# A change to a kernel

A Trainium2 kernel in Tile for eight cores. Each change is traced through the code before it is run; then its result is given, and at the end why.

## The inputs

From the reference program:

~~~python
D_MODEL = 2048
BATCH = 1
SEQ = 256
DEPTH = 2
CHUNK = 64
Q_BLOCK = 128
EPS = 1e-6
M_HEADS = 4
M_DQK = 128
M_DV = 256
F_HEADS = 8
F_DH = 128
G_HEADS = 4
G_DK = 256
G_DV = 512
G_RANK = 16
G_TAU = 16.0
D_FF = 5632
CONV_W = 3
N_EVEN = (DEPTH + 1) // 2
N_ODD = DEPTH // 2
EVEN_SIZES = (M_HEADS * M_DQK, M_HEADS * M_DQK, M_HEADS * M_DV, M_HEADS * M_DV, 2 * M_HEADS,
              F_HEADS * F_DH, F_HEADS * F_DH, F_HEADS * F_DH, F_HEADS)
EVEN_IN = sum(EVEN_SIZES)
EVEN_OUT = M_HEADS * M_DV + F_HEADS * F_DH
ODD_SIZES = (G_HEADS * G_DK, G_HEADS * G_DK, G_HEADS * G_DV, G_HEADS * G_DV, G_RANK)
ODD_IN = sum(ODD_SIZES)
ODD_OUT = G_HEADS * G_DV
kernel_name = "hybrid_mlstm_fox_gla_convffn_block"
~~~

The reference program's inputs, by name, type and shape, before any split over the cores:

~~~text
x: bfloat16 [1, 256, 2048]
c: bfloat16 [1, 2048]
ada_w: bfloat16 [2, 2048, 12288]
ada_b: bfloat16 [2, 12288]
norm_w: bfloat16 [2, 4, 2048]
even_in_w: bfloat16 [1, 2048, 6160]
m_gate_b: bfloat16 [1, 8]
m_norm_w: bfloat16 [1, 1024]
fox_f_b: bfloat16 [1, 8]
even_out_w: bfloat16 [1, 2048, 2048]
odd_in_w: bfloat16 [1, 2048, 6160]
gla_a_w2: bfloat16 [1, 16, 1024]
gla_a_b: bfloat16 [1, 1024]
gla_norm_w: bfloat16 [1, 2048]
odd_out_w: bfloat16 [1, 2048, 2048]
ffn_in_w: bfloat16 [2, 2048, 11264]
ffn_conv_w: bfloat16 [2, 3, 1, 11264]
ffn_conv_b: bfloat16 [2, 11264]
ffn_out_w: bfloat16 [2, 5632, 2048]
~~~

## The kernel

This version passes the check below. Parts that the changes do not touch are left out, as marked.

~~~python
from contextlib import ExitStack
import concourse.bass as bass
from concourse import mybir
BF = mybir.dt.bfloat16
F32 = mybir.dt.float32
I32 = mybir.dt.int32
AF = mybir.ActivationFunctionType
ALU = mybir.AluOpType
AX = mybir.AxisListType
ET = mybir.EngineType
GROUPS = [list(range(8))]
EPS = 1e-6
P = 128
TB = 128
NT = 16
# ... lines 16 to 18 left out
BIG = 1.0e30
MMT = 1.06
def input_shard_spec():
    return {}
class Order:
    def __init__(self):
# ... lines 25 to 32 stand in the diff
        while self.gens:
            g = min(self.gens, key=lambda s: (max(s[1], self.free[s[3]]), s[2], s[1]))
            self.now = max(g[1], self.free[g[3]])
# ... lines 36 to 40 left out
            cost, lat, prio = step[:3]
            if cost and g[3]:
                self.free[g[3]] = self.now + cost
            g[1] = self.now + cost + lat
            g[2] = prio
# ... lines 46 to 50 left out
def build(tc, nc, ins, outs):
    pid = nc.partition_id()
    q4 = pid % 4
    role = pid // 4
    hd = pid // 2
    od = Order()
    ready = set()
    st = ExitStack()
    with st:
        cst = st.enter_context(tc.sbuf_pool(name="cst", bufs=1))
        ring_w = st.enter_context(tc.sbuf_pool(name="ring_w", bufs=RING_W))
        ring_v = st.enter_context(tc.sbuf_pool(name="ring_v", bufs=RING_V))
        act = st.enter_context(tc.sbuf_pool(name="act", bufs=2))
        wk = st.enter_context(tc.sbuf_pool(name="wk", bufs=2))
        ps_mm = st.enter_context(tc.psum_pool(name="psmm", bufs=2))
        ps_yo = st.enter_context(tc.psum_pool(name="psyo", bufs=2))
        ps_at = st.enter_context(tc.psum_pool(name="psat", bufs=2))
        ps_st = st.enter_context(tc.psum_pool(name="psst", bufs=1))
        ps_ad = st.enter_context(tc.psum_pool(name="psad", bufs=1))
        V, S, T, G = nc.vector, nc.scalar, nc.tensor, nc.gpsimd
# ... lines 71 to 79 left out
        def load(dst, src, us):
            np = 4 if us > 2.0 else 2 if us > 1.3 else 1
            n = dst.shape[1] // np
            for p in range(np):
                sl = slice(p * n, (p + 1) * n)
# ... lines 85 to 105 left out
        def wait_for(*chunks):
            t = max(c[1] for c in chunks)
            return max(0.0, t - od.now)
# ... lines 109 to 139 left out
        def load_rest():
            nonlocal w_ea, w_eb, w_ec, w_v, w_eo, w_a0b, w_fi, w_a0c, w_fo, w_a1a, w_a1b, w_ga, w_oq, w_ok, w_ov, w_or, w_oo
            w_ea = [chunk([P, 8, 256], cols(ew, q4 * 256 + role * 1032 + 2048, 256, r), "wea") for r in half_rows]
            w_eb = chunk([P, 16, P], cols(ew, q4 * 128 * (role + 1) + role * 4104, P), "web", 2.9)
# ... lines 144 to 168 left out
            w_oq = ocols(hd * 256)
            w_ok = ocols(hd * 256 + 1024)
            w_ov = ocols(pid * 256 + 2048)
            w_or = ocols(pid * 256 + 4096)
            w_oo = [chunk([P, 2048], ins["odd_out_w"][0, bass.ds(pid * 256 + s * P, P), :], "woo") for s in range(2)]
# ... lines 174 to 180 left out
        one_f = cst.tile([P, P], F32, name="one_f")
        V.memset(one_f[:], 1.0)
        ident_f = cst.tile([P, P], F32, name="ident_f")
        upper = cst.tile([P, P], F32, name="upper")
# ... lines 185 to 188 left out
        maskd = cst.tile([P, P], F32, name="maskd")
        tri(maskd[:], zero_f[:], False, NEG)
# ... lines 191 to 193 left out
        V.tensor_scalar(nupper[:], upper[:], -1.0, None, ALU.mult)
# ... lines 195 to 201 left out
        for hf in range(2):
            nc.gpsimd.dma_start(out=xo[hf][:], in_=ins["x"][0, bass.ds(pid * NT + hf * TB, NT), :])
        mgb = cst.tile([P, 8], BF, name="mgb")
        nc.gpsimd.dma_start(out=mgb[:], in_=ins["m_gate_b"][0:1, :].to_broadcast([P, 8]))
        ffb = cst.tile([P, 8], BF, name="ffb")
        nc.gpsimd.dma_start(out=ffb[:], in_=ins["fox_f_b"][0:1, :].to_broadcast([P, 8]))
        srow = cst.tile([6, P], BF, name="srow")
        nc.gpsimd.dma_start(out=srow[0:2, :], in_=ins["m_norm_w"][0, bass.ds(q4 * 256, 256)].rearrange("(s p) -> s p", p=P))
        nc.gpsimd.dma_start(out=srow[2:4, :], in_=ins["gla_norm_w"][0, bass.ds(pid * 256, 256)].rearrange("(s p) -> s p", p=P))
        nc.gpsimd.dma_start(out=srow[4:6, :], in_=ins["gla_a_b"][0, bass.ds(hd * 256, 256)].rearrange("(s p) -> s p", p=P))
# ... lines 212 to 225 left out
        ml, fx, nml, nhml, floor, fxq, mlq = [rl[:, i:i + 1] for i in range(7)]
        V.tensor_copy(ml, rtab[:, bass.ds(pid, 1)])
        V.tensor_scalar(fx, ml, -1.0, 1.0, ALU.mult, ALU.add)
        V.tensor_scalar(nml, ml, -1.0, None, ALU.mult)
        V.tensor_scalar(nhml, ml, -0.5, None, ALU.mult)
        V.tensor_scalar(floor, fx, NEG, None, ALU.mult)
        V.tensor_scalar(fxq, fx, QS, None, ALU.mult)
        V.tensor_scalar(mlq, ml, QS, None, ALU.mult)
# ... lines 234 to 239 stand in the diff
                n = cc.remote_dma_broadcast_einops(dst, src, remote_sem=recv, repeat=pattern)
                cc.wait_inc(recv, n, acquire=[dst])
        def alltoall(dst, src, stream):
            with tc.collective(replica_groups=GROUPS, shared_outs=[dst], sems=1, stream=stream) as cc:
                (recv,) = cc.sems
# ... lines 245 to 259 stand in the diff
            t = wk.tile([P, n], F32, tag="rs_t", name="rs_t")
            for _ in range(2):
                V.scalar_tensor_tensor(t[:], y[:], -0.5, y[:], ALU.mult, ALU.mult)
# ... lines 263 to 265 left out
                V.scalar_tensor_tensor(y[:], t[:], 1.5, y[:], ALU.add, ALU.mult)
# ... lines 267 to 269 left out
        S.activation(e[:], crow[:], AF.Exp, scale=-1.0)
        V.tensor_scalar(e[:], e[:], BIG, None, ALU.min)
        S.activation(e[:], e[:], AF.Ln, bias=1.0)
        S.activation(e[:], e[:], AF.Exp, scale=-1.0)
# ... lines 274 to 278 left out
        def prep_x(hf):
# ... lines 280 to 283 left out
            S.activation(r[:], ss[:], AF.Ln, bias=epsc[:], scale=1.0 / 2048)
            S.activation(r[:], r[:], AF.Exp, scale=-0.5)
# ... lines 286 to 290 left out
        def prep_x2(hf):
            xn = xns[hf]
            xt = act.tile([P, 16, TB], BF, tag="A", name="xt")
            for g in range(2):
                pt = ptile([P, 8, TB], BF)
                for j in range(8):
                    T.transpose(pt[:, j, :], xn[:, (8 * g + j) * P:(8 * g + j + 1) * P], ident[:])
                if g == 0:
                    V.tensor_copy(xt[:, 8 * g:8 * g + 8, :], pt[:])
                else:
                    S.copy(xt[:, 8 * g:8 * g + 8, :], pt[:])
            xh[hf] = xt
        def prep_own(hf):
            m = cst.tile([P, 16, NT], F32, name="xm%d" % hf)
            pt = ptile([P, 16, NT], BF)
# ... lines 306 to 309 left out
        def gemv(parts, ntile, name):
            pa = ps_ad.tile([P, 16], F32, tag="ad", name="pad_" + name)
# ... lines 312 to 347 left out
        M = {}
        prm = cst.tile([P, 6], F32, name="prm")
        weff = cst.tile([P, 2], F32, name="weff")
        gbias = cst.tile([P, 2], F32, name="gbias")
# ... lines 352 to 367 left out
        def params_b():
            pt = ptile([P, 6], BF)
            T.transpose(pt[:], srow[:], ident[0:6, 0:6])
            V.tensor_copy(prm[:], pt[:])
            V.tensor_scalar(weff[:], prm[:, 0:2], -1.0, ml, ALU.add, ALU.mult)
            V.tensor_scalar(weff[:], weff[:], 1.0, None, ALU.add)
# ... lines 374 to 390 left out
        BULK = "bulk"
# ... lines 392 to 397 left out
        def outproj(ws, ys, hf, mid=None):
            src = act.tile([P, 8, 16, NT], BF, tag="A", name="a2as")
            pos = []
            def group(g):
                po = ptile([P, 4, TB], F32, ps_yo, "yo")
                for jj in range(4):
                    f = 4 * g + jj
                    for i, (w, y) in enumerate(zip(ws, ys)):
                        T.matmul(po[:, jj, :], lhsT=w[0][:, f * P:(f + 1) * P], rhs=y, start=(i == 0), stop=(i == len(ws) - 1))
                pos.append(po[:].rearrange("p j (s t) -> p s j t", t=NT))
                return 4 * len(ws) * 0.067
            def drain(g, rr):
# ... lines 410 to 412 left out
                else:
                    V.tensor_tensor(dst, pos[g], rr[:].rearrange("p (s t) -> p s t", t=NT).unsqueeze(2).to_broadcast([P, 8, 4, NT]), ALU.mult)
            rr = None
            if mid:
                yield group(0), 0, 0
                yield group(1), 0, 0
                rr = yield from mid
# ... lines 420 to 432 left out
            yield 0, 4.2 + (0.7 if mid else 0.0) + (1.0 if od.now < 150 else 0.0), 0
            return rcv
        def bc_t(col):
            return col.unsqueeze(2).to_broadcast([P, 16, NT])
        def bc_j(row):
            return row.unsqueeze(1).to_broadcast([P, 16, NT])
        def sumsq(sq):
            pss = ptile([P, NT], F32, ps_st, "st")
            for j in range(16):
                T.matmul(pss[:], lhsT=m2048[:], rhs=sq[:, j, :], start=(j == 0), stop=(j == 15))
            return pss
# ... lines 444 to 449 stand in the diff
            y = py[:].rearrange("p (j t) -> p j t", t=NT)
            sq = wk.tile([P, 16, NT], BF, name="sq")
            S.activation(sq[:], y, AF.Square)
            yg = wk.tile([P, 16, NT], F32, tag="M", name="yg")
# ... lines 454 to 459 stand in the diff
            yield 0.34, 0.13, 0, "dve"
            if last:
                fb = wk.tile([P, 16, NT], BF, tag="sq", name="fb")
                V.tensor_tensor(fb[:], xm[hf][:], yg[:], ALU.add)
                yield 0.34, 0.2, 0
                return fb
            V.tensor_tensor(xm[hf][:], xm[hf][:], yg[:], ALU.add)
            yield 0.34, 0.13, 0, "dve"
        def renorm(hf, a, sh, fast):
            while a not in M:
                yield 0, 0.3, 0
            sq = wk.tile([P, 16, NT], BF, name="sq")
            S.activation(sq[:], xm[hf][:], AF.Square)
# ... lines 473 to 478 stand in the diff
            yield 0.34, 0.13, 0, "dve"
            hs = act.tile([P, 16, NT], BF, name="hs")
            V.tensor_tensor(hs[:], xa[:], bc_t(M[sh]), ALU.add)
            hr = act.tile([P, 8, 16, NT], BF, tag="B", name="hr")
            allgather(hr[:].rearrange("p r j t -> p r (j t)"), hs[:].rearrange("p j t -> p (j t)"), "R p f -> S p R f", "h%d" % hf)
            yield 0.34, 4.0, BULK
            return hr
        def rhs_g(t):
            return [t[:, :, j, :] for j in range(16)]
        kT = cst.tile([P, 2, 256], BF, name="kT")
        vtok = cst.tile([P, 2, 256], BF, name="vtok")
        bm = [cst.tile([P, 2, TB], F32, name="bmA"), cst.tile([P, 2, 256], F32, name="bmB")]
        lf = cst.tile([P, 2, 2], F32, name="lf")
# ... lines 492 to 608 stand in the diff
            rr = wk.tile([P, TB], F32, name="rr")
            S.activation(rr[:], pn[:], AF.Ln, bias=epsc[:])
            S.activation(rr[:], rr[:], AF.Exp, scale=nhml)
# ... lines 612 to 618 left out
        for i in range(2):
            V.memset(ats[i][:], 0.0)
        abg = prm[:, 4:6]
# ... lines 622 to 705 stand in the diff
                             start=(t == 0), stop=(t == 1), tile_position=(0, 64 * u))
# ... lines 707 to 731 stand in the diff
                    for t in range(2):
                        T.matmul(po[:, s, :], lhsT=Sb[:, t, s * P:(s + 1) * P], rhs=x3[:, t, :], start=False, stop=(t == 1))
# ... lines 734 to 747 stand in the diff
            sn = wk.tile([1, TB], F32, tag="tmp", name="ssn")
            V.tensor_copy(sn[:], pn[:])
# ... lines 750 to 756 stand in the diff
                S.activation(rr[:], pq[:], AF.Ln, bias=epsc[:])
# ... lines 758 to 764 stand in the diff
        mTs = [cst.tile([P, 6, TB], BF, name="mT%d" % i) for i in range(2)]
        for i in range(2):
            V.memset(mTs[i][64:128, 5, :], 0.0)
        def activate(l, hf, c, pu, done):
            t0 = hf * TB
            mT = mTs[hf]
            D = "dve"
            def u(k, i):
# ... lines 773 to 778 stand in the diff
                g = wk.tile([P, TB], F32, tag="cvg", name="cvg")
                S.activation(g[:], pu[:, 1, :], AF.Identity, scale=w(kg, 2), bias=w(kg, 3))
                a = wk.tile([P, TB], F32, tag="cva", name="cva")
                S.activation(a[:], pu[:, 0, :], AF.Identity, scale=w(ka, 2), bias=w(ka, 3))
                yield 0, 1.1, 0.9, D
                V.scalar_tensor_tensor(g[:], u(kg, 1), w(kg, 1), g[:], ALU.mult, ALU.add)
                yield 0.26, 0, 0.9, D
                V.scalar_tensor_tensor(a[:], u(ka, 1), w(ka, 1), a[:], ALU.mult, ALU.add)
                yield 0.26, 0, 0.9, D
                V.scalar_tensor_tensor(g[:], u(kg, 0), w(kg, 0), g[:], ALU.mult, ALU.add)
                ge = wk.tile([P, TB], BF, name="ge")
                S.activation(ge[:], g[:], AF.Gelu_apprx_tanh)
                yield 0.26, 0, 0.9, D
                av = wk.tile([P, TB], BF, name="av")
                V.scalar_tensor_tensor(av[:], u(ka, 0), w(ka, 0), a[:], ALU.mult, ALU.add)
                yield 0.26, 0.5, 0.9, D
                V.tensor_tensor(mT[:, c, :], av[:], ge[:], ALU.mult)
                yield 0.14, 0, 0.9, D
            else:
                S.copy(uu[:, 10, t0 + 2:t0 + 2 + TB], pu[:, 0, :])
                a = wk.tile([P, TB], F32, tag="cva", name="cva")
                S.activation(a[:], pu[:, 0, :], AF.Identity, scale=w(10, 2), bias=w(10, 3))
                yield 0, 0.8, 0.9, D
                V.scalar_tensor_tensor(a[:], u(10, 1), w(10, 1), a[:], ALU.mult, ALU.add)
                yield 0.26, 0.13, 0.9, D
                V.scalar_tensor_tensor(a[:], u(10, 0), w(10, 0), a[:], ALU.mult, ALU.add)
# ... lines 805 to 808 left out
                yield 0.26, 0.6, 0.9, D
                V.tensor_tensor(mT[0:64, 5, :], a[0:64, :], ge[0:64, :], ALU.mult)
                yield 0.2, 0, 0.9, D
            done.add(c)
        def ffn(l, hf, hr):
            rhs = rhs_g(hr)
            wi = w_fi[l]
            done = set()
            if hf == 0:
                S.preload_act_table_set("gelu_apprx_tanh_and_others")
            for c in range(6):
                g = c // 3
# ... lines 821 to 827 stand in the diff
                        if part == 0:
                            yield MMT, 0, BULK
                else:
                    for j in range(16):
                        for part in range(2):
                            o = 64 * part
                            T.matmul(mmv(pu[o:o + 64, 0, :], rhs[j]), lhsT=wi[1][j // 8][part][0][:, j % 8, 256:320], rhs=rhs[j],
                                     start=(j == 0), stop=(j == 15), tile_position=(0, o))
                od.add(activate(l, hf, c, pu, done), od.now + MMT + 0.1, 0.9, None)
                yield MMT, 0, BULK
            while len(done) < 6:
                yield 0, 0.2, 0.8
            w = wait_for(*w_fo[l])
            yield 0, max(0.3, w), 0.8
# ... lines 842 to 847 stand in the diff
                    T.transpose(pt[:, j, :], fb[:, 8 * g + j, :], ident[:])
                evac(fs[:, 1024 * g:1024 * g + 1024], pt[:].rearrange("p a b -> p (a b)"))
            fo = act.tile([P, 2048], BF, tag="C", name="fo")
# ... lines 851 to 854 left out
        def half(hf):
            stage[0] = "E%d" % hf
            h = act.tile([P, 16, TB], BF, tag="B", name="h0")
            for j in range(16):
                if j % 3 != 2:
                    V.tensor_scalar(h[:, j, :], xh[hf][:, j, :], M["a_m0"][:, j:j + 1], M["sh_m0"][:, j:j + 1], ALU.mult, ALU.add)
                else:
                    S.activation(h[:, j, :], xh[hf][:, j, :], AF.Identity, bias=M["sh_m0"][:, j:j + 1], scale=M["a_m0"][:, j:j + 1])
            yield 0, 3.0, 1.0
            def named(gen, name):
                while True:
# ... lines 866 to 870 left out
                    if v[2] is BULK:
# ... lines 872 to 874 left out
            y, mid = yield from named(even(hf, h_wrap(h)), "E%d" % hf)
            ready.add("E%d" % hf)
            rc = yield from named(outproj(w_eo, [y[:, 0, :], y[:, 1, :]], hf, mid), "E%d" % hf)
            yield from named(residual(rc, hf, "gw_m0", hf == 0), "E%d" % hf)
            hr = yield from named(renorm(hf, "a_f0", "sh_f0", hf == 0), "E%d" % hf)
            while hf == 1 and "F00" not in ready:
                yield 0, 0.3, 1.0
            ys = yield from named(ffn(0, hf, hr), "F0%d" % hf)
            ready.add("F0%d" % hf)
            rc = yield from named(outproj(w_fo[0], ys, hf), "F0%d" % hf)
            if hf == 1:
                load_tail(1)
            yield from named(residual(rc, hf, "gw_f0", hf == 1), "F0%d" % hf)
            hr = yield from named(renorm(hf, "a_m1", "sh_m1", hf == 1), "F0%d" % hf)
            while hf == 1 and "state" not in ready:
                yield 0, 0.3, 1.0
            y, mid = yield from named(odd(hf, hr), "O%d" % hf)
            rc = yield from named(outproj(w_oo, [y[:, 0, :], y[:, 1, :]], hf, mid), "O%d" % hf)
            yield from named(residual(rc, hf, "gw_m1", hf == 0), "O%d" % hf)
            hr = yield from named(renorm(hf, "a_f1", "sh_f1", hf == 0), "O%d" % hf)
            while hf == 1 and "F10" not in ready:
                yield 0, 0.3, 1.0
            ys = yield from named(ffn(1, hf, hr), "F1%d" % hf)
            ready.add("F1%d" % hf)
            rc = yield from named(outproj(w_fo[1], ys, hf), "F1%d" % hf)
            fb = yield from named(residual(rc, hf, "gw_f1", hf == 1, True), "F1%d" % hf)
            yield from named(store(hf, fb), "F1%d" % hf)
# ... lines 902 to 904 left out
        def modulations():
            rcv = yield from gemv([(w_a0b, 2, 0, 6)], 6, "mod0b")
            mod = biased(rcv, 0, 2, 3, 0, 6, "mod0bm")
            M["gw_m0"] = gatew(mod[:, 0:16], 16, "gw_m0")
            M["sh_f0"] = mod[:, 16:32]
            M["a_f0"] = affine(mod[:, 32:48], 32, "a_f0")
            rcv = yield from gemv([(w_a0c, 8, 0, 2), (w_a1a, 4, 2, 4)], 6, "mod0c")
            modc = biased(rcv, 0, 5, 1, 0, 2, "mod0cm")
            M["gw_f0"] = gatew(modc[:], 48, "gw_f0")
            moda = biased(rcv, 1, 0, 2, 2, 4, "mod1am")
            M["sh_m1"] = moda[:, 0:16]
            M["a_m1"] = affine(moda[:, 16:32], 64, "a_m1")
            rcv = yield from gemv([(w_a1b, 2, 0, 8)], 8, "mod1b")
            mod = biased(rcv, 1, 2, 4, 0, 8, "mod1bm")
            M["gw_m1"] = gatew(mod[:, 0:16], 80, "gw_m1")
            M["sh_f1"] = mod[:, 16:32]
            M["a_f1"] = affine(mod[:, 32:48], 96, "a_f1")
            M["gw_f1"] = gatew(mod[:, 48:64], 112, "gw_f1")
        def startup():
# ... lines 924 to 927 left out
            while True:
# ... lines 929 to 938 left out
            mod = biased(rcv, 0, 0, 2, 0, 4, "mod0am")
            M["sh_m0"] = mod[:, 0:16]
            M["a_m0"] = affine(mod[:, 16:32], 0, "a_m0")
# ... lines 942 to 958 stand in the diff
        od.add(startup(), 4.0, 0)
        od.run()
~~~

## The check

Each version is built for the chip and then run in the instruction-level simulator with its race detector on. The run must end, and the outputs must be finite and agree with the reference within bounds. A version can fail by a data race, a semaphore race, a deadlock, NaN or inf, wrong values, a read of memory that it has not written, or a refusal by the build. The simulator fills memory that was never written with NaN and refuses most reads of bytes that still belong to an earlier tile. Tile gives a tile its slot at its first write; tiles of one tag take their slots in the order in which the code first writes them, while other ready work may be reordered; a deadlock over slots is found when the kernel is built.

## Change 1, to the kernel above

~~~diff
--- before.py
+++ after.py
@@ -25,8 +25,11 @@
         self.now = 0.0
         self.free = {"pe": 0.0, "dve": 0.0, None: 0.0}
         self.gens = []
+        self.held = {"at": 0, "mm": 0, "st": 0}
     def add(self, gen, ready=0.0, prio=0, eng="pe"):
         self.gens.append([gen, ready, prio, eng])
+    def room(self, tag):
+        return self.held[tag] < (1 if tag == "st" else 2)
     def use(self, eng, t):
         self.free[eng] = max(self.free[eng], self.now) + t
     def run(self):
@@ -234,6 +237,13 @@
         def ptile(shape, dt=F32, pool=None, tag="at"):
             return (pool or ps_at).tile(shape, dt, tag=tag, name="p%s_%s" % (tag, stage[0]))
         stage = ["init"]
+        def bank(tag, prio):
+            while not od.room(tag):
+                yield 0, 0.1, prio
+        def hold(tag):
+            od.held[tag] += 1
+        def release(tag):
+            od.held[tag] -= 1
         def allgather(dst, src, pattern, stream):
             with tc.collective(replica_groups=GROUPS, shared_outs=[dst], sems=1, stream=stream) as cc:
                 (recv,) = cc.sems
@@ -245,15 +255,18 @@
                 n = cc.remote_dma_broadcast_einops(dst, src, remote_sem=recv, rearrange="R p S f -> S p R f")
                 cc.wait_inc(recv, n, acquire=[dst])
         def rsqrt(src, n, fast):
+            hold("st")
             y = wk.tile([P, n], F32, tag="rs_y", name="rs_y")
             if fast:
                 S.activation(y[:], src, AF.Ln, bias=epsc[:])
                 S.activation(y[:], y[:], AF.Exp, scale=-0.5)
+                release("st")
                 yield 0.25, 0.8, 0, "dve"
                 return y
             yield 0.25, 0.15, 0, "dve"
             v = wk.tile([P, n], F32, tag="rs_v", name="rs_v")
             V.tensor_scalar(v[:], src, EPS, None, ALU.add)
+            release("st")
             yield 0.08, 0.13, 0, "dve"
             V.tensor_scalar(y[:].bitcast(I32), v[:].bitcast(I32), -0.5, float(0x5F3759DF), ALU.mult, ALU.add)
             yield 0.08, 0.13, 0, "dve"
@@ -444,6 +457,7 @@
         def residual(rcv, hf, gw, fast, last=False):
             while gw not in M:
                 yield 0, 0.3, 0
+            yield from bank("st", 0)
             py = ptile([P, 256], F32, ps_st, "st")
             for r in range(8):
                 T.matmul(py[:], lhsT=ident[:], rhs=rcv[:, r, :], start=(r == 0), stop=(r == 7))
@@ -454,6 +468,7 @@
             V.tensor_tensor(yg[:], y, bc_t(M[gw]), ALU.mult)
             od.use("dve", 0.34)
             yield 1.06, 0.8, 0
+            yield from bank("st", 0)
             pss = sumsq(sq)
             r = yield from rsqrt(pss[:], NT, fast)
             V.tensor_tensor(yg[:], yg[:], bc_j(r[:]), ALU.mult)
@@ -473,6 +488,7 @@
             xa = wk.tile([P, 16, NT], F32, tag="xa", name="xa")
             V.tensor_tensor(xa[:], xm[hf][:], bc_t(M[a]), ALU.mult)
             yield 0.34, 0.2, 0
+            yield from bank("st", 0)
             pss = sumsq(sq)
             r = yield from rsqrt(pss[:], NT, fast)
             V.tensor_tensor(xa[:], xa[:], bc_j(r[:]), ALU.mult)
@@ -492,117 +508,177 @@
         def even(hf, h):
             sl = slice(hf * TB, (hf + 1) * TB)
             ns = (hf + 1) * TB
+            D = "dve"
+            done = set()
             w = wait_for(w_g)
             if w:
                 yield 0, w, BULK
+            yield from bank("at", BULK)
             pz = ptile([P, 12])
+            hold("at")
             for j in range(16):
                 T.matmul(pz[:, 0:8], lhsT=h[:, j, :], rhs=w_g[0][:, j, :], start=(j == 0), stop=(j == 15))
-            z = wk.tile([P, 2], F32, name="z")
-            c0 = q4 * (role + 1)
-            V.tensor_tensor(z[:, 0:1], pz[:, bass.ds(c0, 1)], gbias[:, 0:1], ALU.add)
-            V.tensor_tensor(z[:, 1:2], pz[:, bass.ds(q4 * (role + 1) + 4 - role * 3, 1)], gbias[:, 1:2], ALU.add)
-            az = wk.tile([P, 2], F32, name="az")
-            S.activation(az[:], z[:], AF.Abs)
-            S.activation(az[:], az[:], AF.Exp, scale=-1.0)
-            S.activation(az[:], az[:], AF.Ln, bias=1.0)
-            ls = wk.tile([P, 2], F32, name="ls")
-            V.scalar_tensor_tensor(ls[:], z[:], 0.0, az[:], ALU.min, ALU.subtract)
-            dl = wk.tile([P, 1], F32, name="dl")
-            V.tensor_tensor(dl[:], ls[:, 0:1], ls[:, 1:2], ALU.subtract)
-            V.scalar_tensor_tensor(lf[:, hf, 0:1], dl[:], fx, ls[:, 1:2], ALU.mult, ALU.add)
-            V.tensor_copy(lf[:, hf, 1:2], ls[:, 1:2])
             ii = wk.tile([P, 1], F32, name="ii")
-            V.tensor_tensor(ii[:], z[:, 0:1], ml, ALU.mult)
+            def gates():
+                z = wk.tile([P, 2], F32, name="z")
+                c0 = q4 * (role + 1)
+                V.tensor_tensor(z[:, 0:1], pz[:, bass.ds(c0, 1)], gbias[:, 0:1], ALU.add)
+                V.tensor_tensor(z[:, 1:2], pz[:, bass.ds(q4 * (role + 1) + 4 - role * 3, 1)], gbias[:, 1:2], ALU.add)
+                release("at")
+                az = wk.tile([P, 2], F32, name="az")
+                S.activation(az[:], z[:], AF.Abs)
+                S.activation(az[:], az[:], AF.Exp, scale=-1.0)
+                S.activation(az[:], az[:], AF.Ln, bias=1.0)
+                yield 0.3, 1.0, 0.4, D
+                ls = wk.tile([P, 2], F32, name="ls")
+                V.scalar_tensor_tensor(ls[:], z[:], 0.0, az[:], ALU.min, ALU.subtract)
+                V.tensor_tensor(ii[:], z[:, 0:1], ml, ALU.mult)
+                dl = wk.tile([P, 1], F32, name="dl")
+                V.tensor_tensor(dl[:], ls[:, 0:1], ls[:, 1:2], ALU.subtract)
+                V.tensor_copy(lf[:, hf, 1:2], ls[:, 1:2])
+                V.scalar_tensor_tensor(lf[:, hf, 0:1], dl[:], fx, ls[:, 1:2], ALU.mult, ALU.add)
+                yield 0.55, 0.1, 0.4, D
+                done.add("gates")
+            od.add(gates(), od.now + 0.5 + 0.2, 0.4, D)
             yield 0.5, wait_for(*w_ea), BULK
+            yield from bank("mm", BULK)
             pa = ptile([P, 2, TB], F32, ps_mm, "mm")
+            hold("mm")
             for s in range(2):
                 project(pa[:, s, :], lambda j: w_ea[j // 8][0][:, j % 8, s * P:(s + 1) * P], h)
                 if s == 0:
-                    yield MMT + 0.5 * (1 - hf), 0, BULK
+                    yield MMT, 0, BULK
             tq = wk.tile([P, 2, TB], F32, tag="tq", name="tq")
-            V.tensor_scalar(tq[:], pa[:], fxq, None, ALU.mult)
             og = wk.tile([P, 2, TB], F32, tag="og", name="og")
-            S.activation(og[:], pa[:], AF.Exp, scale=nml)
+            def outgate():
+                V.tensor_scalar(tq[:], pa[:], fxq, None, ALU.mult)
+                S.activation(og[:], pa[:], AF.Exp, scale=nml)
+                release("mm")
+                yield 0.3, 0.6, 0.5, D
+                V.tensor_scalar(og[:], og[:], BIG, ml, ALU.min, ALU.mult)
+                S.activation(og[:], og[:], AF.Ln, bias=1.0)
+                S.activation(og[:], og[:], AF.Exp, scale=-1.0)
+                yield 0.3, 1.2, 0.5, D
+                while "weff" not in ready:
+                    yield 0, 0.1, 0.5, D
+                V.tensor_tensor(og[:], og[:], weff[:].unsqueeze(2).to_broadcast([P, 2, TB]), ALU.mult)
+                yield 0.34, 0, 0.5, D
+            od.add(outgate(), od.now + MMT + 0.2, 0.4, D)
             yield MMT, 0, BULK
-            pb = ptile([P, 2, TB])
+            while "gates" not in done:
+                yield 0, 0.1, BULK
+            yield from bank("at", BULK)
+            pbf = ptile([P, 2 * TB + 2])
+            hold("at")
+            pb = pbf[:, 0:2 * TB].rearrange("p (s t) -> p s t", s=2)
+            pf = pbf[:, 2 * TB:2 * TB + 2]
             for s in range(2):
                 if hf == 1:
                     T.matmul(pb[:, s, :], lhsT=lf[:, 0, s:s + 1].to_broadcast([P, P]), rhs=none_f[:], start=True, stop=False)
                 T.matmul(pb[:, s, :], lhsT=lf[:, hf, s:s + 1].to_broadcast([P, P]), rhs=nupper[:], start=(hf == 0), stop=False)
                 T.matmul(pb[:, s, :], lhsT=ii[:].to_broadcast([P, P]), rhs=ident_f[:], start=False, stop=True)
-            pf = ptile([P, 2])
             if hf == 1:
-                T.matmul(pf[:], lhsT=one_f[:], rhs=lf[:, 0, :], start=True, stop=False)
-            T.matmul(pf[:], lhsT=upper[:], rhs=lf[:, hf, :], start=(hf == 0), stop=True)
-            V.tensor_tensor(bm[hf][:, :, ns - TB:ns], pb[:], maskd[:].unsqueeze(1).to_broadcast([P, 2, P]), ALU.add)
-            if hf == 0:
-                S.copy(bm[1][:, :, 0:TB], pb[:])
+                T.matmul(pf, lhsT=one_f[:], rhs=lf[:, 0, :], start=True, stop=False)
+            T.matmul(pf, lhsT=upper[:], rhs=lf[:, hf, :], start=(hf == 0), stop=True)
             Fc = wk.tile([P, 2], F32, name="Fc")
-            V.tensor_copy(Fc[:], pf[:])
-            yield 1.2, wait_for(w_eb), BULK
+            def bias_rows():
+                V.tensor_tensor(bm[hf][:, :, ns - TB:ns], pb, maskd[:].unsqueeze(1).to_broadcast([P, 2, P]), ALU.add)
+                if hf == 0:
+                    S.copy(bm[1][:, :, 0:TB], pb)
+                V.tensor_copy(Fc[:], pf)
+                release("at")
+                yield 0.45, 0, 0.4, D
+            od.add(bias_rows(), od.now + 1.2 + 0.5 * hf + 0.2, 0.4, D)
+            yield 1.2 + 0.5 * hf, wait_for(w_eb), BULK
+            yield from bank("mm", BULK)
             pq2 = ptile([P, 2, TB], F32, ps_mm, "mm")
+            hold("mm")
             project(pq2[:, 0, :], lambda j: w_eb[0][:, j, :], h)
             yield MMT, wait_for(w_ec), BULK
             project(pq2[:, 1, :], lambda j: w_ec[0][:, j, :], h)
             qT = wk.tile([P, 2, TB], BF, name="qT")
-            V.scalar_tensor_tensor(qT[:], pq2[:, 0:1, :].to_broadcast([P, 2, TB]), mlq, tq[:], ALU.mult, ALU.add)
-            tk = wk.tile([P, TB], F32, tag="tmp", name="tk")
-            V.tensor_scalar(tk[:], pq2[:, 0, :], fx, None, ALU.mult)
-            V.scalar_tensor_tensor(kT[:, 0, sl], pq2[:, 1, :], ml, tk[:], ALU.mult, ALU.add)
-            S.copy(kT[:, 1, sl], pq2[:, 1, :])
+            def qk():
+                V.scalar_tensor_tensor(qT[:], pq2[:, 0:1, :].to_broadcast([P, 2, TB]), mlq, tq[:], ALU.mult, ALU.add)
+                tk = wk.tile([P, TB], F32, tag="tmp", name="tk")
+                V.tensor_scalar(tk[:], pq2[:, 0, :], fx, None, ALU.mult)
+                yield 0.6, 0.13, 0.3, D
+                V.scalar_tensor_tensor(kT[:, 0, sl], pq2[:, 1, :], ml, tk[:], ALU.mult, ALU.add)
+                S.copy(kT[:, 1, sl], pq2[:, 1, :])
+                release("mm")
+                yield 0.26, 0.3, 0.3, D
+                done.add("qk")
+            od.add(qk(), od.now + MMT + 0.2, 0.3, D)
             yield MMT, wait_for(*w_v), BULK
+            yield from bank("mm", BULK)
             pv = ptile([P, 256], F32, ps_mm, "mm")
             for j in range(16):
                 T.matmul(pv[:], lhsT=h[:, j, :], rhs=w_v[j // 8][0][:, j % 8, :], start=(j == 0), stop=(j == 15))
             S.copy(vtok[:, hf, :], pv[:])
+            yield 2.1, 0, 0
+            while "qk" not in done:
+                yield 0, 0.1, 0
+            yield from bank("at", 0)
             pq = ptile([P, 2, 256])
+            hold("at")
             for s in range(2):
                 T.matmul(pq[:, s, 0:ns], lhsT=qT[:, s, :], rhs=kT[:, s, 0:ns], start=True, stop=True)
+            yield 0.25, 0.25, 0, D
             L = wk.tile([P, 2, 256], F32, tag="L", name="L")
             V.scalar_tensor_tensor(L[:, :, 0:ns], pq[:, :, 0:ns], fx, bm[hf][:], ALU.mult, ALU.add)
+            Mt = wk.tile([P, 2, 256], F32, tag="M", name="M")
+            S.activation(Mt[:, :, 0:ns], pq[:, :, 0:ns], AF.Identity, scale=ml, bias=fx)
+            release("at")
+            yield 0.4 + 0.27 * hf, 0.13, 0, D
             mx = wk.tile([P, 8], F32, name="mx")
             V.tensor_reduce(mx[:, 0:2], L[:, :, 0:ns], AX.X, ALU.max)
+            yield 0.33 + 0.27 * hf, 0.13, 0, D
             V.tensor_scalar(mx[:, 2:4], mx[:, 0:2], floor, -1.0, ALU.max, ALU.mult)
-            Mt = wk.tile([P, 2, 256], F32, tag="M", name="M")
-            S.activation(Mt[:, :, 0:ns], pq[:, :, 0:ns], AF.Identity, scale=ml, bias=fx)
             W = wk.tile([P, 2, 256], F32, tag="W", name="W")
             for s in range(2):
                 S.activation(W[:, s, 0:ns], L[:, s, 0:ns], AF.Exp, bias=mx[:, 2 + s:3 + s])
             eg = wk.tile([P, 2], F32, name="eg")
             V.tensor_tensor(eg[:], mx[:, 2:4], Fc[:], ALU.subtract)
             S.activation(eg[:], eg[:], AF.Exp, scale=ml)
-            V.tensor_scalar(og[:], og[:], BIG, ml, ALU.min, ALU.mult)
-            S.activation(og[:], og[:], AF.Ln, bias=1.0)
-            S.activation(og[:], og[:], AF.Exp, scale=-1.0)
-            yield 2.1 + 0.3, 2.0 + 0.5 * hf, 0
+            yield 0.25, 0.9 + 0.2 * hf, 0, D
             for s in range(2):
                 V.scalar_tensor_tensor(W[:, s, 0:ns], W[:, s, 0:ns], 1.0, Mt[:, s, 0:ns], ALU.mult, ALU.mult, accum_out=mx[:, 4 + s:5 + s])
             V.tensor_scalar(eg[:], eg[:], ml, None, ALU.mult)
+            yield 0.6 + 0.27 * hf, 0.1, 0, D
             V.scalar_tensor_tensor(mx[:, 6:8], mx[:, 4:6], -1.0, mx[:, 4:6], ALU.mult, ALU.max)
+            yield 0.07, 0.12, 0, D
             V.tensor_tensor(mx[:, 6:8], mx[:, 6:8], eg[:], ALU.max)
+            yield 0.07, 0.12, 0, D
             V.reciprocal(mx[:, 6:8], mx[:, 6:8])
+            yield 0.07, 0.12, 0, D
             sn = wk.tile([P, 2, 256], BF, name="sn")
             for s in range(2):
                 V.tensor_scalar(sn[:, s, 0:ns], W[:, s, 0:ns], mx[:, 6 + s:7 + s], None, ALU.mult)
-            yield 0, 1.9 + 0.3 * hf, 0
+            yield 0.26 + 0.2 * hf, 0.15, 0
+            yield from bank("at", 0)
             ptr = ptile([P, 2, 256], BF)
+            hold("at")
             for s in range(2):
                 for b in range(hf + 1):
                     T.transpose(ptr[:, s, b * TB:(b + 1) * TB], sn[:, s, b * TB:(b + 1) * TB], ident[:])
+            yield 0.2, 0.25, 0, D
             sT = wk.tile([P, 2, 256], BF, name="sT")
             V.tensor_copy(sT[:, :, 0:ns], ptr[:, :, 0:ns])
-            V.tensor_tensor(og[:], og[:], weff[:].unsqueeze(2).to_broadcast([P, 2, TB]), ALU.mult)
-            yield 0.3, 0.6, 0
+            release("at")
+            yield 0.2 + 0.13 * hf, 0.15, 0
+            yield from bank("at", 0)
             ph = ptile([P, 2, TB])
+            hold("at")
             for s in range(2):
                 for b in range(hf + 1):
                     T.matmul(ph[:, s, :], lhsT=vtok[:, b, s * P:(s + 1) * P], rhs=sT[:, s, b * TB:(b + 1) * TB], start=(b == 0), stop=(b == hf))
+            yield 0.2 + 0.13 * hf, 0.2, 0, D
             y = wk.tile([P, 2, TB], BF, name="ymix")
             V.tensor_tensor(y[:], ph[:], og[:], ALU.mult)
             sq = wk.tile([P, 2, TB], BF, name="hsq")
             S.activation(sq[:], ph[:], AF.Square)
-            yield 0.3, 0.45, 0
+            release("at")
+            yield 0.34, 0.25, 0
+            yield from bank("st", 0)
             pn = ptile([P, TB], F32, ps_st, "st")
             for s in range(2):
                 T.matmul(pn[:], lhsT=m256[:], rhs=sq[:, s, :], start=(s == 0), stop=(s == 1))
@@ -622,84 +698,138 @@
         gnw = prm[:, 2:4]
         def odd(hf, hr):
             rhs = rhs_g(hr)
+            D = "dve"
+            done = set()
             w = wait_for(w_ga)
             if w:
                 yield 0, w, BULK
+            yield from bank("at", BULK)
             pg = ptile([16, TB], F32)
             project(pg[:], lambda j: w_ga[0][:, j, :], rhs)
             ga = wk.tile([16, TB], BF, name="ga")
-            V.tensor_copy(ga[:], pg[:])
+            S.copy(ga[:], pg[:])
             hc = act.tile([P, 16, TB], BF, tag="A", name="hc")
-            V.tensor_copy(hc[:].rearrange("p j (r t) -> p r j t", t=NT), hr[:])
+            hv = hc[:].rearrange("p j (r t) -> p r j t", t=NT)
+            def copy_h():
+                for g in range(4):
+                    V.tensor_copy(hv[:, 2 * g:2 * g + 2], hr[:, 2 * g:2 * g + 2])
+                    yield 0.3, 0, 0.7, D
             yield MMT, wait_for(*w_oq), BULK
             def qkproj(wt, dst, scale):
+                yield from bank("mm", BULK)
                 pp = ptile([P, 2, TB], F32, ps_mm, "mm")
+                hold("mm")
                 for t in range(2):
                     project(pp[:, t, :], lambda j: wt[j // 8][0][:, j % 8, t * P:(t + 1) * P], rhs)
                     if t == 0:
                         yield MMT, 0, BULK
                 S.activation(dst[:], pp[:], AF.Copy, scale=scale)
-            qT = wk.tile([P, 2, TB], BF, tag="qT", name="oqT")
-            yield from qkproj(w_oq, qT, 1.0 / 16.0)
+                release("mm")
+            yield from bank("at", BULK)
             pz = ptile([P, 2, TB])
+            hold("at")
             for t in range(2):
                 T.matmul(pz[:, t, :], lhsT=aw2[:, t * P:(t + 1) * P], rhs=ga[:], start=True, stop=True)
-            z = wk.tile([P, 2, TB], F32, tag="L", name="oz")
-            V.tensor_tensor(z[:], pz[:], abg.unsqueeze(2).to_broadcast([P, 2, TB]), ALU.add)
-            az = wk.tile([P, 2, TB], F32, tag="W", name="oaz")
-            S.activation(az[:], z[:], AF.Abs)
-            S.activation(az[:], az[:], AF.Exp, scale=-1.0)
-            S.activation(az[:], az[:], AF.Ln, bias=1.0)
+            qT = wk.tile([P, 2, TB], BF, tag="qT", name="oqT")
+            k_T = wk.tile([P, 2, TB], BF, name="okT")
+            q1 = wk.tile([P, 2, TB], BF, tag="sn", name="q1")
+            k1 = wk.tile([P, 2, TB], BF, tag="sT", name="k1")
+            x2 = wk.tile([P, 2, TB], BF, name="x2")
+            x3 = wk.tile([P, 2, TB], BF, name="x3")
+            IT = 1.0 / 16.0
+            def decay():
+                z = wk.tile([P, 2, TB], F32, tag="L", name="oz")
+                V.tensor_tensor(z[:], pz[:], abg.unsqueeze(2).to_broadcast([P, 2, TB]), ALU.add)
+                release("at")
+                az = wk.tile([P, 2, TB], F32, tag="W", name="oaz")
+                S.activation(az[:], z[:], AF.Abs)
+                S.activation(az[:], az[:], AF.Exp, scale=-1.0)
+                S.activation(az[:], az[:], AF.Ln, bias=1.0)
+                yield 0.34, 1.7, 0.4, D
+                V.scalar_tensor_tensor(z[:], z[:], 0.0, az[:], ALU.min, ALU.subtract)
+                yield 0.34, 0.13, 0.4, D
+                cum = wk.tile([P, 2, TB], F32, tag="M", name="cum")
+                for t in range(2):
+                    V.tensor_tensor_scan(cum[:, t, :], one_f[:], z[:, t, :], 0.0, ALU.mult, ALU.add)
+                    yield 0.3, 0.13 * t, 0.4, D
+                d1 = wk.tile([P, 4, 64], F32, tag="tq", name="d1")
+                cv = cum[:].rearrange("p t (u i) -> p (t u) i", i=64)
+                V.tensor_tensor(d1[:], cv, cv[:, :, 31:32].to_broadcast([P, 4, 64]), ALU.subtract)
+                yield 0.34, 0.13, 0.4, D
+                V.tensor_scalar(d1[:], d1[:], 640.0, -640.0, ALU.min, ALU.max)
+                e1 = wk.tile([P, 2, TB], BF, name="e1")
+                e2 = wk.tile([P, 2, TB], BF, name="e2")
+                d1f = d1[:].rearrange("p (t u) i -> p t (u i)", t=2)
+                S.activation(e1[:], d1f, AF.Exp, scale=IT)
+                S.activation(e2[:], d1f, AF.Exp, scale=-IT)
+                yield 0.26, 0, 0.4, D
+                d2 = wk.tile([P, 2, TB], F32, tag="xa", name="d2")
+                V.tensor_tensor(d2[:], cum[:], cum[:, :, 63:64].to_broadcast([P, 2, TB]), ALU.subtract)
+                yield 0.34, 0.13, 0.4, D
+                V.scalar_tensor_tensor(d2[:], d2[:], -1.0, d2[:], ALU.mult, ALU.min)
+                e3 = wk.tile([P, 2, TB], BF, name="e3")
+                S.activation(e3[:], d2[:], AF.Exp, scale=IT)
+                e4 = wk.tile([P, 2, TB], BF, name="e4")
+                yield 0.34, 0, 0.4, D
+                if hf == 0:
+                    d3 = wk.tile([P, 2, TB], F32, tag="tq", name="d3")
+                    V.tensor_tensor(d3[:], cum[:], cum[:, :, 127:128].to_broadcast([P, 2, TB]), ALU.subtract)
+                    S.activation(e4[:], d3[:], AF.Exp, scale=-IT)
+                    yield 0.34, 0, 0.4, D
+                else:
+                    S.activation(e4[:], cum[:], AF.Exp, scale=IT)
+                while "qk" not in done:
+                    yield 0, 0.1, 0.4, D
+                V.tensor_tensor(q1[:], qT[:], e1[:], ALU.mult)
+                yield 0.2, 0, 0.4, D
+                V.tensor_tensor(k1[:], k_T[:], e2[:], ALU.mult)
+                yield 0.2, 0, 0.4, D
+                V.tensor_tensor(x2[:, :, 0:64], k_T[:, :, 0:64], e3[:, :, 0:64], ALU.mult)
+                V.tensor_tensor(x2[:, :, 64:128], qT[:, :, 64:128], e3[:, :, 64:128], ALU.mult)
+                yield 0.26, 0, 0.4, D
+                V.tensor_tensor(x3[:], k_T[:] if hf == 0 else qT[:], e4[:], ALU.mult)
+                yield 0.2, 0.1, 0.4, D
+                done.add("x")
+            od.add(decay(), od.now + 0.2 + 0.2, 0.4, D)
+            od.add(copy_h(), od.now + 2.0, 0.7, D)
+            yield from qkproj(w_oq, qT, 1.0 / 16.0)
             yield MMT + 0.2, wait_for(*w_ok), BULK
-            V.scalar_tensor_tensor(z[:], z[:], 0.0, az[:], ALU.min, ALU.subtract)
-            cum = wk.tile([P, 2, TB], F32, tag="M", name="cum")
-            for t in range(2):
-                V.tensor_tensor_scan(cum[:, t, :], one_f[:], z[:, t, :], 0.0, ALU.mult, ALU.add)
-            IT = 1.0 / 16.0
-            d1 = wk.tile([P, 4, 64], F32, tag="tq", name="d1")
-            cv = cum[:].rearrange("p t (u i) -> p (t u) i", i=64)
-            V.tensor_tensor(d1[:], cv, cv[:, :, 31:32].to_broadcast([P, 4, 64]), ALU.subtract)
-            V.tensor_scalar(d1[:], d1[:], 640.0, -640.0, ALU.min, ALU.max)
-            k_T = wk.tile([P, 2, TB], BF, name="okT")
             yield from qkproj(w_ok, k_T, 1.0)
-            e1 = wk.tile([P, 2, TB], BF, name="e1")
-            e2 = wk.tile([P, 2, TB], BF, name="e2")
-            d1f = d1[:].rearrange("p (t u) i -> p t (u i)", t=2)
-            S.activation(e1[:], d1f, AF.Exp, scale=IT)
-            S.activation(e2[:], d1f, AF.Exp, scale=-IT)
-            d2 = wk.tile([P, 2, TB], F32, tag="xa", name="d2")
-            V.tensor_tensor(d2[:], cum[:], cum[:, :, 63:64].to_broadcast([P, 2, TB]), ALU.subtract)
-            V.scalar_tensor_tensor(d2[:], d2[:], -1.0, d2[:], ALU.mult, ALU.min)
-            e3 = wk.tile([P, 2, TB], BF, name="e3")
-            S.activation(e3[:], d2[:], AF.Exp, scale=IT)
-            e4 = wk.tile([P, 2, TB], BF, name="e4")
-            if hf == 0:
-                V.tensor_tensor(d2[:], cum[:], cum[:, :, 127:128].to_broadcast([P, 2, TB]), ALU.subtract)
-                S.activation(e4[:], d2[:], AF.Exp, scale=-IT)
-            else:
-                S.activation(e4[:], cum[:], AF.Exp, scale=IT)
-            q1 = wk.tile([P, 2, TB], BF, tag="sn", name="q1")
-            V.tensor_tensor(q1[:], qT[:], e1[:], ALU.mult)
-            k1 = wk.tile([P, 2, TB], BF, tag="sT", name="k1")
-            V.tensor_tensor(k1[:], k_T[:], e2[:], ALU.mult)
-            x2 = wk.tile([P, 2, TB], BF, name="x2")
-            V.tensor_tensor(x2[:, :, 0:64], k_T[:, :, 0:64], e3[:, :, 0:64], ALU.mult)
-            V.tensor_tensor(x2[:, :, 64:128], qT[:, :, 64:128], e3[:, :, 64:128], ALU.mult)
-            x3 = wk.tile([P, 2, TB], BF, name="x3")
-            V.tensor_tensor(x3[:], k_T[:] if hf == 0 else qT[:], e4[:], ALU.mult)
-            yield MMT, wait_for(*w_or), BULK
+            yield MMT, 0.6, BULK
+            done.add("qk")
+            yield 0, wait_for(*w_or), BULK
+            yield from bank("mm", BULK)
             pr = ptile([P, 2, TB], F32, ps_mm, "mm")
+            hold("mm")
             for s in range(2):
                 project(pr[:, s, :], lambda j: w_or[j // 8][0][:, j % 8, s * P:(s + 1) * P], rhs)
-                yield MMT, 0, BULK
-            eo = wk.tile([P, 2, TB], F32, tag="W", name="eo")
-            S.activation(eo[:], pr[:], AF.Exp, scale=-1.0)
-            prs = wk.tile([P, 2, TB], F32, tag="L", name="prs")
-            S.copy(prs[:], pr[:])
-            V.tensor_scalar(eo[:], eo[:], BIG, None, ALU.min)
-            S.activation(eo[:], eo[:], AF.Ln, bias=1.0)
-            S.activation(eo[:], eo[:], AF.Exp, scale=-1.0)
+                if s == 0:
+                    yield MMT, 0, BULK
+            gg = wk.tile([P, 2, TB], F32, tag="og", name="gg")
+            def outgate():
+                eo = wk.tile([P, 2, TB], F32, tag="W", name="eo")
+                S.activation(eo[:], pr[:], AF.Exp, scale=-1.0)
+                prs = wk.tile([P, 2, TB], F32, tag="L", name="prs")
+                S.copy(prs[:], pr[:])
+                release("mm")
+                yield 0, 0.6, 0.5, D
+                V.tensor_scalar(eo[:], eo[:], BIG, None, ALU.min)
+                S.activation(eo[:], eo[:], AF.Ln, bias=1.0)
+                S.activation(eo[:], eo[:], AF.Exp, scale=-1.0)
+                yield 0.26, 1.2, 0.5, D
+                for s in range(2):
+                    V.scalar_tensor_tensor(gg[:, s, :], prs[:, s, :], gnw[:, s:s + 1], eo[:, s, :], ALU.mult, ALU.mult)
+                    yield 0.26, 0, 0.5, D
+            od.add(outgate(), od.now + MMT + 0.2, 0.5, None)
+            yield MMT, 0, BULK
+            while "x" not in done:
+                yield 0, 0.1, BULK
+            while od.held["at"]:
+                yield 0, 0.1, BULK
             pa = ptile([P, TB])
+            hold("at")
+            if hf == 0:
+                hold("at")
             for u in range(2):
                 for t in range(2):
                     T.matmul(pa[64 * u:64 * u + 64, 64 * u:64 * u + 64], lhsT=k1[:, t, 64 * u:64 * u + 64], rhs=q1[:, t, 64 * u:64 * u + 64],
@@ -707,25 +837,35 @@
             for t in range(2):
                 T.matmul(pa[0:64, 64:128], lhsT=x2[:, t, 0:64], rhs=x2[:, t, 64:128], start=(t == 0), stop=(t == 1), tile_position=(0, 0))
             at = ats[hf]
-            V.tensor_tensor(at[0:64, :], pa[0:64, :], upper[0:64, :], ALU.mult)
-            V.tensor_tensor(at[64:128, 64:128], pa[64:128, 64:128], upper[64:128, 64:128], ALU.mult)
+            k3 = cst.tile([P, 256], BF, name="k3") if hf == 0 else None
+            pk = ptile([P, 256], BF) if hf == 0 else None
             if hf == 0:
-                pk = ptile([P, 256], BF)
                 for t in range(2):
                     T.transpose(pk[:, t * P:(t + 1) * P], x3[:, t, :], ident[:])
-                k3 = cst.tile([P, 256], BF, name="k3")
-                V.tensor_copy(k3[:], pk[:])
+            def masked():
+                V.tensor_tensor(at[0:64, :], pa[0:64, :], upper[0:64, :], ALU.mult)
+                V.tensor_tensor(at[64:128, 64:128], pa[64:128, 64:128], upper[64:128, 64:128], ALU.mult)
+                release("at")
+                yield 0.35, 0, 0.4, D
+                if hf == 0:
+                    V.tensor_copy(k3[:], pk[:])
+                    release("at")
+                    yield 0.3, 0, 0.4, D
+                done.add("at")
+            od.add(masked(), od.now + 0.5 + 0.2, 0.4, D)
             yield 0.5, wait_for(*w_ov), BULK
+            yield from bank("mm", BULK)
             pv = ptile([P, 256], F32, ps_mm, "mm")
             for j in range(16):
                 T.matmul(pv[:], lhsT=hc[:, j, :], rhs=w_ov[j // 8][0][:, j % 8, :], start=(j == 0), stop=(j == 15))
             vt = wk.tile([P, 256], BF, name="ovt")
             S.copy(vt[:], pv[:])
-            gg = wk.tile([P, 2, TB], F32, tag="og", name="gg")
-            for s in range(2):
-                V.scalar_tensor_tensor(gg[:, s, :], prs[:, s, :], gnw[:, s:s + 1], eo[:, s, :], ALU.mult, ALU.mult)
-            yield 2.1, 0.4, 0
+            yield 2.1, 0.5, 0
+            while "at" not in done:
+                yield 0, 0.1, 0
+            yield from bank("at", 0)
             po = ptile([P, 2, TB])
+            hold("at")
             for s in range(2):
                 T.matmul(po[:, s, :], lhsT=vt[:, s * P:(s + 1) * P], rhs=at[:], start=True, stop=(hf == 0))
                 if hf == 1:
@@ -734,14 +874,20 @@
             sq = wk.tile([P, 2, TB], BF, name="hsq")
             S.activation(sq[:], po[:], AF.Square)
             y = wk.tile([P, 2, TB], BF, name="ymix")
-            V.tensor_tensor(y[:], gg[:], po[:], ALU.mult)
             if hf == 0:
+                yield from bank("at", 0)
                 pS = ptile([P, 2, 256])
                 for t in range(2):
                     T.matmul(pS[:, t, :], lhsT=k3[:, t * P:(t + 1) * P], rhs=vt[:], start=True, stop=True)
                 S.copy(Sb[:], pS[:])
                 ready.add("state")
-            yield 0.5 + (0.3 if hf == 0 else 0.0), 0.4 + wait_for(*w_oo), 0
+            def gated():
+                V.tensor_tensor(y[:], gg[:], po[:], ALU.mult)
+                release("at")
+                yield 0.34, 0, 0.3, D
+            od.add(gated(), od.now + 0.5, 0.3, D)
+            yield 0.4 + (0.2 if hf == 0 else 0.1), 0.3, 0
+            yield from bank("st", 0)
             pn = ptile([1, TB], F32, ps_st, "st")
             for s in range(2):
                 T.matmul(pn[:], lhsT=m512[:], rhs=sq[:, s, :], start=(s == 0), stop=(s == 1))
@@ -750,7 +896,8 @@
             sr = wk.tile([8, TB], F32, tag="tmp", name="ssr")
             allgather(sr[:], sn[:], "R p f -> S (R p) f", "h%d" % hf)
             def norm():
-                yield 0, 3.0, 0
+                yield 0, 2.5, 0
+                yield from bank("st", 0)
                 pq = ptile([P, TB], F32, ps_st, "st")
                 T.matmul(pq[:], lhsT=pm[:], rhs=sr[:], start=True, stop=True)
                 rr = wk.tile([P, TB], F32, name="rr")
@@ -758,7 +905,7 @@
                 S.activation(rr[:], rr[:], AF.Exp, scale=-0.5)
                 yield 0.3, 0.6, 0
                 return rr
-            yield 0.15, 0, 0
+            yield 0.15, 0.3 + wait_for(*w_oo), 0
             return y, norm()
         uu = cst.tile([P, 11, 258], BF, name="uu")
         V.memset(uu[:, :, 0:2], 0.0)
@@ -773,6 +920,7 @@
                 return uu[:, k, t0 + i:t0 + i + TB]
             def w(k, i):
                 return cw[:, k, 4 * l + i:4 * l + i + 1]
+            release("mm")
             if c < 5:
                 S.copy(uu[:, c:c + 6:5, t0 + 2:t0 + 2 + TB], pu[:])
                 ka, kg = c, c + 5
@@ -821,7 +969,9 @@
                 w = wait_for(*[k for r in wi[g] for k in r])
                 if w:
                     yield 0, w, BULK
+                yield from bank("mm", BULK)
                 pu = ptile([P, 2, TB], F32, ps_mm, "mm")
+                hold("mm")
                 if c < 5:
                     for part in range(2):
                         project(pu[:, part, :], lambda j: wi[g][j // 8][part][0][:, j % 8, (c - 3 * g) * P:(c - 3 * g + 1) * P], rhs)
@@ -842,6 +992,7 @@
             return [mTs[hf][:, c, :] for c in range(6)]
         def store(hf, fb):
             fs = act.tile([NT, 2048], BF, tag="A", name="fs")
+            yield from bank("at", 0)
             for g in range(2):
                 pt = ptile([NT, 8, P], BF)
                 for j in range(8):
@@ -942,17 +1093,24 @@
             od.add(half(0), od.now + 0.5, 0)
             od.add(second(), od.now + 5.2, 0)
             od.add(modulations(), od.now + 8.0, 0)
-            yield 0, 9.0, 1
+            yield 0, 4.0, 0.5
+            yield from bank("at", 0.5)
+            params_b()
+            ready.add("weff")
+            yield 0.1, 5.0, 1
+            yield from bank("at", 1)
             prep_own(0)
-            params_b()
             load_conv()
             yield 0, 24.0, 1
+            yield from bank("at", 1)
             params_c()
         def second():
             prep_xn(1)
             yield 0.7, 0.3, 0.5
+            yield from bank("at", 0.5)
             prep_x2(1)
             yield 3.0, 0.8, 0.5
+            yield from bank("at", 0.5)
             prep_own(1)
             yield 0.5, 0, 0.5
             yield from half(1)
~~~

### Trace

**Step 1. The diff, hunk by hunk.**
- `Order`: `held` counters for "at", "mm", "st"; `room` gives limits 2, 2, 1.
- `bank`, `hold`, `release`: trace-time helpers, with no instruction and no semaphore.
- `rsqrt`, `residual`, `renorm`: `bank("st", 0)` before each "st" tile, and a hold across the slow path's yield.
- `even`: DVE work moves into generators `gates`, `outgate`, `bias_rows`, `qk`. `pb` and `pf` share one tile `pbf`, [P, 258] F32. `Mt` and the `og` chain move.
- `odd`: `copy_h`, `decay`, `outgate`, `masked`, `gated`; `d3` is new under tag "tq"; `ga` goes to ScalarE.
- `norm`, `activate`, `ffn`, `store`: bank, hold or release.
- `startup`, `second`: `params_b` moves earlier; `ready.add("weff")`.

**Step 2. Do holds balance?** An unreleased hold makes `bank` poll for ever.
- "mm": even `pa`/`outgate`, `pq2`/`qk`; odd `qkproj` (both inside), `pr`/`outgate`; ffn `pu`/`activate`. `pv` is read by `S.copy` in the same step, unheld. Equal.
- "at", even: `pz`/`gates`, `pbf`/`bias_rows`, then `pq`, `ptr`, `ph` inline. Equal.
- "at", odd: `pz`/`decay`; `pa` plus `pk` when hf is 0 make two holds, and `masked` releases once, then again under `if hf == 0`; `po`/`gated`. Equal.
- "st": one hold in `rsqrt`, released on both branches.

Each `bank` falls to its `ptile` and `hold` with no yield between, so no second generator can slip in. `even`'s `outgate` releases "mm" before it polls "weff", so that poll holds no bank.

**Step 3. Can trace-time polls block each other?** `while od.held["at"]` in `odd` wants zero. Holders elsewhere are `gates`, `bias_rows` and `even`'s inline phases, and none of them asks for another bank before its release. `odd` hf 0 holds `po` and asks again for `pS`; the other half can hold the second bank, but releases it without needing `po`. Every poll adds at least 0.1 to its ready time, so `now` moves on. No cycle.

**Step 4. PSUM sharing in `pbf`.** 258 × 4 = 1032 bytes, inside one 2 KiB bank. Groups in it: s=0, s=1, then `pf`. Does a later `start=True` spoil an earlier sum? The Trainium skill's PSUM page says that such a matmul clears the bits, not the data, over the bank; here each group ends before the next begins on TensorE, so finished data stay. Hf 1: `pf` starts with `one_f`, then adds `upper`; nothing comes between. The VectorE and ScalarE reads in `bias_rows` hit one bank, but both are accesses of one tile, which Tile serializes. `pa` in `odd` keeps its three sequential groups, and only written regions are read.

**Step 5. Is each traced before its reader?** Tile derives dependencies in trace order, so a reader traced first would see unwritten bytes, or what an earlier write left there.
- `ii`, `lf`: `pb` waits on "gates", added after both writes. Closed.
- `qT`, `kT` in even: "qk" is added after both steps. Closed.
- `q1`, `k1`, `x2`, `x3`: "x" comes after all four; `decay` itself waits for "qk", added after both projections' `S.activation`. Closed.
- `at`, `k3`: "at" is added after both. `k3` is None only when hf is 1, where neither `masked` nor `pS` uses it.
- `weff`: `ready.add("weff")` follows `params_b()`. Closed.
- `bm`, `Fc`: no flag. `bias_rows` is ready at 1.4 (hf 0) after its add; the reader follows 1.2, two MMT and 2.1, some 5.4 later. About 4 of margin.
- `og`: no flag. `outgate` takes about 3 from its ready time; `y` comes after `pb`, two projections, `pv` and the softmax chain, over 10 later. It also waits for "weff", due about 4 after half 0 starts.
- `hc`: no flag. `copy_h` needs 4 × 0.3 of DVE from 2.0; its reader comes after five MMT, "x" and `pa`. `decay` leaves latency gaps of about 2, and `activate` steps at 0.9 rank below its 0.7.
- `gg`: `gated` follows `outgate` by "x", `pa` and 2.1 of `pv`.

**Step 6. The tightest one: `y` in `odd`.** `gated` is ready at now+0.5 on DVE with priority 0.3, unflagged. For hf 1 the main path yields 0.5 with latency 0.3, then 0.15 with 0.3; `outproj` traces `group(0)`, which reads `y`, no sooner than now+1.25. For hf 0 it is 1.35. Could DVE be booked past that? One booking would have to run over 0.75 beyond the ready time, or several priority-0 steps queue. At that stage the other half is in its FFN: `activate` steps are 0.26 at priority 0.9, and `residual`/`renorm` steps 0.34 with gaps. The 0.87 step belongs to `even` hf 1, an earlier stage. It should hold, on a margin and not on a flag; the omitted run-loop and `drain` lines leave it short of certain.

**Step 7. Late reads after release.** `activate` calls `release("mm")` first, but `S.copy` and both `Identity` activations on `pu` precede its first yield, as does c=5's pair. In `outgate` of odd, `eo` and `prs` read `pr` before `release`. `gates` reads `pz` twice before release. Lines 805–808 are not shown.

**Step 8. SBUF slots, bufs=2.** "L": `z` ends at the scans, and `prs` comes later. "W": `az`, then `eo`. "tq": `d1` is read by `e1`, `e2` before `d3` is written. "xa": `d2` beside the other half's `xa`. "M": `cum` or `Mt` beside the other half's `yg`. "og": `gg` of half 0 takes `og` of half 0's slot, whose last reader was `y` in E0. "A": `hc` is first written a little later, still before its reader. No third tile needs a slot whose last reader depends on that tile. No tag grows.

**Step 9. Operands and closures.** `S.copy(ga[:], pg[:])` reads PSUM and writes bf16 SBUF, which ScalarE may do. `L` and `Mt` each take one PSUM tensor. `pz`, `pa`, `pb`, `pq2`, `pr`, `po` are each bound once in their function, so late binding finds the right tile. `prep_own(0)` runs about 0.1 later than before, ahead of `residual` after a whole `even`, an `outproj` and a wait of at least 4.2.

**Step 10. Weighing.** No certain fault stands. The riskiest new access is `outproj`'s read of `y`, written in `gated`; `od.add(gated(), od.now + 0.5, 0.3, D)` against the two later yields closes it by time only. Failing there would be a read of unwritten memory. The forecast is a pass.

Verdict before the run: it passes the check (chance of passing: 80 in 100).

### Result

The version passed the check.

## Why change 1 passed

A near version read memory that it had not written, or went out of bounds:

~~~text
concourse.bass_interp.WorkerFailure: Worker process crashed during simulation: 1 (exit code 1), 2 (exit code 1), 3 (exit code 1), 4 (exit code 1), 5 (exit code 1), 6 (exit code 1), 7 (exit code 1), 8 (exit code 1)
Worker 1 raised RuntimeError: Attempt to read data for sbuf tensor weff_224 (id: 43) accessed memory that's uninitialized
(The other workers' errors are in this exception's `raised`, and on stderr.)
~~~

From that version to this one:

~~~diff
--- before.py
+++ after.py
@@ -560,4 +560,6 @@
                 S.activation(og[:], og[:], AF.Exp, scale=-1.0)
                 yield 0.3, 1.2, 0.5, D
+                while "weff" not in ready:
+                    yield 0, 0.1, 0.5, D
                 V.tensor_tensor(og[:], og[:], weff[:].unsqueeze(2).to_broadcast([P, 2, TB]), ALU.mult)
                 yield 0.34, 0, 0.5, D
@@ -1092,8 +1094,11 @@
             od.add(second(), od.now + 5.2, 0)
             od.add(modulations(), od.now + 8.0, 0)
-            yield 0, 9.0, 1
+            yield 0, 4.0, 0.5
+            yield from bank("at", 0.5)
+            params_b()
+            ready.add("weff")
+            yield 0.1, 5.0, 1
             yield from bank("at", 1)
             prep_own(0)
-            params_b()
             load_conv()
             yield 0, 24.0, 1
~~~

The change moves much of `even`'s VectorE work into separately scheduled generators, so a reader can now be traced before its writer, and Tile's dependencies follow trace order. The place that could most easily break is the product in `outgate`: `V.tensor_tensor(og[:], og[:], weff[:].unsqueeze(2)...)`. Before the change that line stood late in `even`, after the `sn` yield; in the generator it comes two steps after the first projection.

In the printed lines `weff` is written only in `params_b`, first at `V.tensor_scalar(weff[:], prm[:, 0:2], ...)`. In the near version `startup` reached it after `yield 0, 9.0, 1`, and `outgate` had no test, so the read was traced first. The message says this: "sbuf tensor weff_224 ... accessed memory that's uninitialized".

Two edits differ here. `while "weff" not in ready:` holds the product until `ready.add("weff")`, which follows `params_b()` in the same step; this orders the write first on every schedule. The wait of 4.0 and the earlier `params_b()` only shorten the poll. The poll comes after `release("mm")`, so it keeps no bank from the other generators.

The rule, a write must be traced before its read, is supported by the code and the message. The reads of `y`, `gg`, `hc`, `og`, `bm`, `Fc` and `tq` have no flag; this run's order served them.

On a chip. No chip run of this version is shown, and a pass in the simulator leaves that open.

The trace in hindsight. Step 5 decided it, with "`ready.add("weff")` follows `params_b()`. Closed." Step 10 instead named the read of `y` as riskiest; the neighbouring failure was at `weff`.

False in part: step 5's "Closed" for `lf` and `kT`. Each call of `even` makes its own `done`, so the flags cover one half only; half 1's reads of `lf[:, 0, ...]` and of the first 128 columns of `kT` depend on half 0's `gates` and `qk`, and no printed flag orders them. Step 5 also leaves out `tq`, which `outgate` writes and `qk` reads without a flag, and its "five MMT" before the reader of `hc` counts as six after `copy_h` is added, so that margin is larger than stated.

Step 9's "`prep_own(0)` runs about 0.1 later than before" recounts correctly, `bank` polling aside: the old wait was 9.0, and the new ones are 4.0, then 0.1 and 5.0, so 9.1.

Step 6's 1.25 and 1.35 recount correctly: 0.5+0.3+0.15+0.3 and 0.6+0.3+0.15+0.3. Its claim rests on the omitted run loop and on estimated DVE load, as do step 5's margins for `bm`, `og`, `hc` and `gg`. The pass settles those orders for this build, since trace order is fixed when built.

To carry over. When inline work moves into a separately scheduled generator, check for every buffer it reads or writes that a flag, not an estimated delay, makes the writer be traced before the reader.
